# A change to a kernel

A Trainium2 kernel in Tile. Each change is traced through the code before it is run; then its result is given, and at the end why.

## The inputs

From the reference program:

~~~python
D_MODEL = 1024
BATCH = 1
SEQ = 128
DEPTH = 1
DEC_BATCH = 1
DEC_SEQ = 512
PAST_LEN = 128
GRID_W = 64
N_MIXERS = 2
BRANCH_WIDTH = D_MODEL
N_FOURIER_GROUPS = 4
HEAD_DIM = 64
N_HEADS = BRANCH_WIDTH // HEAD_DIM
N_KV_HEADS = 4
GQA_GROUP = N_HEADS // N_KV_HEADS
KV_WIDTH = N_KV_HEADS * HEAD_DIM
WINDOW = 128
BLOCK = 128
ROPE_THETA = 10000.0
EPS = 1e-6
NEG_INF = -1e30
kernel_name = "hybrid_fnet_swa_dit_step"
_drawn_inputs = setup_inputs
def setup_inputs(seed: int = 0) -> dict:
    key = jax.random.key(seed)
    ks = jax.random.split(key, 24)
    f32 = jnp.float32
    D, E = D_MODEL, BRANCH_WIDTH
    nrm = lambda k, shape, s: jax.random.normal(k, shape, f32) * s
    return {
        "x_prompt": nrm(ks[0], (BATCH, SEQ, D), 1.0),
        "x_sample": nrm(ks[1], (DEC_BATCH, DEC_SEQ, D), 1.0),
        "cache_k_l1": nrm(ks[2], (DEC_BATCH, PAST_LEN, N_KV_HEADS, HEAD_DIM), 1.0),
        "cache_v_l1": nrm(ks[3], (DEC_BATCH, PAST_LEN, N_KV_HEADS, HEAD_DIM), 1.0),
        "c": nrm(ks[4], (DEC_BATCH, D), 1.0),
        "c_ctx": nrm(ks[5], (D,), 1.0),
        "norm_w_l0": 1.0 + nrm(ks[6], (D,), 0.02),
        "w_mod_l0": nrm(ks[7], (D, 3 * D), 0.5 * D ** -0.5),
        "b_mod_l0": nrm(ks[8], (3 * D,), 0.02),
        "w_in_l0": nrm(ks[9], (D, 2 * E), D ** -0.5),
        "w_out_l0": nrm(ks[10], (E, D), E ** -0.5),
        "norm_w_l1": 1.0 + nrm(ks[11], (D,), 0.02),
        "w_mod_l1": nrm(ks[12], (D, 3 * D), 0.5 * D ** -0.5),
        "b_mod_l1": nrm(ks[13], (3 * D,), 0.02),
        "w_in_l1": nrm(ks[14], (D, 2 * E + 2 * KV_WIDTH), D ** -0.5),
        "q_norm_w_l1": 1.0 + nrm(ks[15], (HEAD_DIM,), 0.02),
        "k_norm_w_l1": 1.0 + nrm(ks[16], (HEAD_DIM,), 0.02),
        "sink_l1": nrm(ks[17], (N_HEADS,), 0.5),
        "w_out_l1": nrm(ks[18], (E, D), E ** -0.5),
    }
def setup_inputs(seed=0):
    import zlib
    import numpy as np
    out = dict(_drawn_inputs(seed))
    spreads = {}
    factors = {'norm_w_l0': 8.0, 'b_mod_l0': 4.866}
    for name, (base, spread) in spreads.items():
        noise = np.random.default_rng([zlib.crc32(name.encode()), seed]).standard_normal(out[name].shape)
        drawn = base * np.exp(spread * noise) if base else spread * noise
        out[name] = __import__('jax').numpy.asarray(drawn.astype(out[name].dtype))
    for name, factor in factors.items():
        out[name] = (out[name] * factor).astype(out[name].dtype)
    return out
~~~

## The kernel

This version passes the check below. Lines that stand in the diff are not repeated here, as marked.

~~~python
from contextlib import ExitStack
import numpy as np
import concourse.bass as bass
import concourse.tile as tile
from concourse import mybir
from concourse._compat import with_exitstack
F32 = mybir.dt.float32
F32R = mybir.dt.float32r
F16 = mybir.dt.float16
AF = mybir.ActivationFunctionType
ALU = mybir.AluOpType
PSUM = bass.MemoryType.PSUM
P = 128
D = 1024
SL = 512
SC = 128
T = SL + SC
KT = D // P
G = 4
EPS = 1e-6
X_BITS = 8
T_BITS = 23
DESCALE = 2.0 ** -(X_BITS + T_BITS)
BINS = np.concatenate([4 * np.arange(64), 4 * np.arange(64) + 2, 2 * np.arange(128) + 1])
ORDER_L = np.concatenate([BINS, [256], 512 - BINS[1:]])
ORDER_C = np.concatenate([np.arange(64), [64], 128 - np.arange(1, 64)])
ORDER_K = np.concatenate([np.arange(128), [128], 256 - np.arange(1, 128)])
ORDER_E = np.concatenate([256 * g + ORDER_K for g in range(G)])
C_EE, C_EO, C_O0, C_O1, C_CT = 0, 128, 256, 512, 768
# ... lines 30 to 37 stand in the diff
        return np.cos(ang), np.sin(ang)
    s = np.arange(128)
    out = np.zeros((P, C_SEQ))
    c, q = cs(4 * np.arange(64), s, 512)
    q[:, 0] = np.where(s % 2 == 0, 1.0, -1.0)
    out[:, C_EE : C_EE + 128] = np.concatenate([c, q], 1)
    c, q = cs(4 * np.arange(64) + 2, s, 512)
    out[:, C_EO : C_EO + 128] = np.concatenate([c, q], 1)
    for base, at in ((0, C_O0), (128, C_O1)):
        c, q = cs(2 * np.arange(128) + 1, s + base, 512)
        out[:, at : at + 256] = np.concatenate([c, q], 1)
    out *= 2.0**T_BITS / np.sqrt(512 * 256.0)
# ... lines 50 to 56 stand in the diff
    for j in range(2):
        c = 128 * j + np.arange(128)
        ang = 2 * np.pi * ((c[:, None] * k[None, :]) % 256) / 256
        out[:, C_COS + 128 * j : C_COS + 128 * (j + 1)] = np.cos(ang)
        out[:, C_SIN + 128 * j : C_SIN + 128 * (j + 1)] = -np.sin(ang)
    out[:, C_ALT] = np.where(np.arange(128) % 2 == 0, 1.0, -1.0)
    return out.astype(np.float32)
def misc_tables():
# ... lines 65 to 71 stand in the diff
    out[:, C_KV + 1] = 128 / np.sqrt(128 * 256.0)
    return out.astype(np.float32)
# ... lines 74 to 278 stand in the diff
        n = 0
# ... lines 280 to 307 stand in the diff
        nc.vector.tensor_copy(y2[:, 257:512], y1[:, 1:256])
        nc.scalar.copy(y2[0:1, 0:257], pe[0:1, 0:257])
        nc.scalar.copy(y2[0:1, 257:512], pe[0:1, 1:256])
    def channel_context():
# ... lines 312 to 461 stand in the diff
    col = lambda v: f(v).reshape(KT, P).T
    b = f(b_mod)
# ... lines 464 to 472 stand in the diff
                [col(f(c)[0]), col(c_ctx), col(norm_w), col(b[:D]), col(b[D : 2 * D]), col(b[2 * D :])],
                1,
            )
# ... lines 476 to 486 stand in the diff
def kernel(
    x_prompt, x_sample, c, c_ctx, norm_w_l0, w_mod_l0, b_mod_l0, w_in_l0, w_out_l0, **unused
):
    import concourse.bacc as bacc
    from concourse.bass_utils import run_bass_kernel_spmd as run
    arrays = layout(
        x_prompt, x_sample, c, c_ctx, norm_w_l0, w_mod_l0, b_mod_l0, w_in_l0, w_out_l0
    )
    nc = bacc.Bacc("TRN2", target_bir_lowering=False, num_devices=1)
    args, maps = {}, {}
    for name, v in arrays.items():
        maps[f"in_{name}"] = v
        args[name] = nc.dram_tensor(
            f"in_{name}", v.shape, mybir.dt.from_np(v.dtype), kind="ExternalInput"
        ).ap()
    args["out_l"] = nc.dram_tensor("out_l", (D, SL), F32, kind="ExternalOutput").ap()
    args["out_c"] = nc.dram_tensor("out_c", (SC, D), F32, kind="ExternalOutput").ap()
    with tile.TileContext(nc) as tc:
        fourier_step(tc, args)
    r = run(nc, [maps], core_ids=[0]).results[0]
    y_sample = np.empty((1, SL, D), np.float32)
    y_sample[0, ORDER_L] = r["out_l"].T
    y_prompt = np.empty((1, SC, D), np.float32)
    y_prompt[0, ORDER_C] = r["out_c"]
    return y_prompt, y_sample, None, None
~~~

## The check

Each version is built for the chip and then run in the instruction-level simulator with its race detector on. The run must end, and the outputs must be finite and agree with the reference within bounds. A version can fail by a data race, a semaphore race, a deadlock, NaN or inf, wrong values, a read of memory that it has not written, or a refusal by the build. The simulator fills memory that was never written with NaN and refuses most reads of bytes that still belong to an earlier tile. Tile gives a tile its slot at its first write; tiles of one tag take their slots in the order in which the code first writes them, while other ready work may be reordered; a deadlock over slots is found when the kernel is built. The race detector takes semaphore waits and drains, with what follows from them, as order. Queue order serves between TensorE's matmuls and transposes, except in the row-tile case below; on another engine it does not order a compute instruction's write after an earlier compute instruction's read, whatever the distance. It also counts as data races, when nothing orders them, two engines on one PSUM bank and 32-partition quadrant, reads included; two matmuls from different row tiles of one tiling mode into one bank and quadrant; and two Pool instructions in which different Q7 cores both read or both write the same 16 partitions, the cores being counted from each operand's start partition. A wait on an engine's compute instruction covers its earlier compute instructions. Most reads of SBUF or PSUM bytes last written under another tensor's name are refused, padding included.

## Change 1, to the kernel above

~~~diff
--- before.py
+++ after.py
@@ -30,8 +30,8 @@
 C_SEQ = 896
 C_COS, C_SIN, C_ALT = 0, 256, 512
 C_CH = 640
-C_ID, C_SELB, C_SEL, C_KV = 0, 128, 256, 258
-C_MISC = 260
+C_ID, C_SEL, C_KV = 0, 128, 130
+C_MISC = 132
 def seq_tables():
     def cs(bins, rows, n):
         ang = 2 * np.pi * ((rows[:, None] * bins[None, :]) % n) / n
@@ -50,7 +50,7 @@
     c, q = cs(np.arange(64), ORDER_C, 128)
     q[:, 0] = np.where(ORDER_C % 2 == 0, 1.0, -1.0)
     out[:, C_CT : C_CT + 128] = np.concatenate([c, q], 1) * (2.0**T_BITS / np.sqrt(128 * 256.0))
-    return out.astype(np.float32)
+    return out
 def channel_tables():
     out = np.zeros((P, C_CH))
     k = np.arange(128)
@@ -65,7 +65,6 @@
     out = np.zeros((P, C_MISC))
     out[:, C_ID : C_ID + 128] = np.eye(128)
     for j in range(4):
-        out[32 * j + 1, C_SELB : C_SELB + 128] = 1.0
         out[32 * j, C_SEL] = 1.0
         out[32 * j + 1, C_SEL + 1] = 1.0
     out[:, C_KV] = 512 / np.sqrt(512 * 256.0)
@@ -74,205 +73,250 @@
 @with_exitstack
 def fourier_step(ctx: ExitStack, tc: tile.TileContext, a):
     nc = tc.nc
+    ctx.enter_context(tc.manual_schedule())
     const = ctx.enter_context(tc.tile_pool(name="const", bufs=1))
     xpool = ctx.enter_context(tc.tile_pool(name="xpool", bufs=KT))
-    ypool = ctx.enter_context(tc.tile_pool(name="ypool", bufs=1))
-    upool = ctx.enter_context(tc.tile_pool(name="upool", bufs=8))
-    wpool = ctx.enter_context(tc.tile_pool(name="wpool", bufs=4))
-    mpool = ctx.enter_context(tc.tile_pool(name="mpool", bufs=3))
+    wpool = ctx.enter_context(tc.tile_pool(name="wpool", bufs=5))
+    mpool = ctx.enter_context(tc.tile_pool(name="mpool", bufs=4))
     tmp = ctx.enter_context(tc.tile_pool(name="tmp", bufs=2))
-    ps = ctx.enter_context(tc.tile_pool(name="ps", bufs=8, space=PSUM))
-    def bank(name):
-        return ps.tile([P, 512], F32, tag="bank", name=name)
+    acc_ps = ctx.enter_context(tc.tile_pool(name="acc_ps", bufs=1, space=PSUM))
+    side_ps = ctx.enter_context(tc.tile_pool(name="side_ps", bufs=3, space=PSUM))
     p1_cm = tc.tile_pool(name="p1", bufs=1)
     p1 = p1_cm.__enter__()
+    def bank(name):
+        return side_ps.tile([P, 512], F32, tag="side", name=name)
     small = const.tile([P, 6 * KT], F32, name="small")
     misc = const.tile([P, C_MISC], F32, name="misc")
     nc.scalar.dma_start(small, a["small"])
-    seq = p1.tile([P, C_SEQ], F32, name="seq")
-    xn = {}
-    for i in (0, 2, 1, 3):
-        xn[i] = p1.tile([P, D], F32, name=f"xn{i}")
-        nc.sync.dma_start(xn[i], a["x_nat"][i])
-    nc.sync.dma_start(seq, a["seq"])
-    xn[4] = p1.tile([P, D], F32, name="xn4")
-    nc.sync.dma_start(xn[4], a["x_nat"][4])
     nc.scalar.dma_start(misc, a["misc"])
     ident = misc[:, C_ID : C_ID + 128]
     sel = misc[:, C_SEL : C_SEL + 2]
+    H = D // 2
+    xn = [p1.tile([P, D], F32, name=f"xn{i}") for i in range(5)]
+    for i in (0, 2, 1):
+        nc.sync.dma_start(xn[i], a["x_nat"][i])
+    for h in range(2):
+        nc.sync.dma_start(xn[3][:, H * h : H * h + H], a["x_nat"][3][:, H * h : H * h + H])
+    wm = {}
+    def load_mod(k):
+        for q in range(2):
+            wm[k, q] = mpool.tile([P, 4, 256], F32, name=f"wm{k}_{q}", tag="wm")
+            nc.sync.dma_start(wm[k, q], a["w_mod"][k, :, 4 * q : 4 * q + 4, :])
+    load_mod(0)
+    seq_h = const.tile([P, C_SEQ], F16, name="seq_h")
+    seq_l = const.tile([P, C_SEQ], F16, name="seq_l")
+    nc.sync.dma_start(seq_h, a["seq_h"])
+    nc.sync.dma_start(seq_l, a["seq_l"])
+    raw, wsplit = {}, {}
+    def load_piece(n):
+        if n < 48:
+            c, k = divmod(n, KT)
+            src = a["w_in"][c, k] if c < 4 else a["w_out"][c - 4, k]
+            raw[n] = wpool.tile([P, 512], F32, name=f"ws{n}", tag="ws")
+            nc.sync.dma_start(raw[n], src)
+    def split_piece(n):
+        if n < 48:
+            t = raw.pop(n)
+            hi = wpool.tile([P, 512], F32R, name=f"wh{n}", tag="wh")
+            lo = wpool.tile([P, 512], F32R, name=f"wl{n}", tag="wl")
+            nc.scalar.copy(hi, t)
+            nc.vector.tensor_tensor(lo, t, hi, op=ALU.subtract)
+            wsplit[n] = (hi, lo)
+    load_piece(0)
+    load_mod(1)
+    load_piece(1)
+    nc.sync.dma_start(xn[4], a["x_nat"][4])
+    load_piece(2)
+    load_mod(2)
+    mhalf = const.tile([P, 1], F32, name="mhalf")
+    warm = const.tile([P, 1], F32, name="warm")
     cs = const.tile([P, KT, 32], F32, name="cs")
+    b_zero = const.tile([P, 2, 257], F32, name="b_zero")
+    bc_zero = const.tile([P, G, 65], F32, name="bc_zero")
+    nc.gpsimd.memset(mhalf, -0.5)
+    nc.scalar.activation(warm, mhalf, AF.Silu)
     nc.gpsimd.memset(cs, 0.0)
+    nc.gpsimd.memset(b_zero, 0.0)
+    nc.gpsimd.memset(bc_zero, 0.0)
     for j in range(2):
         nc.scalar.activation(cs[:, :, j], small[:, j * KT : (j + 1) * KT], AF.Silu)
     nw = small[:, 2 * KT : 3 * KT]
     b_shift = small[:, 3 * KT : 4 * KT]
-    b_gate = small[:, 5 * KT : 6 * KT]
     b_scale = const.tile([P, KT], F32, name="b_scale")
+    nw2 = const.tile([P, KT], F32, name="nw2")
     nc.gpsimd.tensor_scalar(b_scale, small[:, 4 * KT : 5 * KT], 1.0, None, ALU.add)
-    seq_h = const.tile([P, C_SEQ], F16, name="seq_h")
-    seq_l = const.tile([P, C_SEQ], F16, name="seq_l")
-    nc.scalar.copy(seq_h, seq)
-    nc.vector.tensor_tensor(seq_l, seq, seq_h, op=ALU.subtract)
-    ss = const.tile([P, 5], F32, name="ss")
+    nc.gpsimd.tensor_scalar(nw2, nw, DESCALE, None, ALU.mult)
+    ss = const.tile([P, 6], F32, name="ss")
     r256 = const.tile([P, 5], F32, name="r256")
-    mhalf = const.tile([P, 1], F32, name="mhalf")
-    nc.gpsimd.memset(mhalf, -0.5)
-    for i in (0, 2, 1, 3, 4):
+    c1, c0 = 2.0 ** (-2 * X_BITS) / D, EPS * 2.0 ** (-2 * X_BITS)
+    def square(i, cols, at):
         junk = p1.tile([P, D], mybir.dt.bfloat16, name="junk")
-        nc.scalar.activation(junk, xn[i], AF.Square, accum_out=ss[:, i : i + 1])
+        nc.scalar.activation(junk[:, cols], xn[i][:, cols], AF.Square, accum_out=ss[:, at : at + 1])
+    def rms(i, at, plus=None):
         v = tmp.tile([P, 1], F32, name="v")
         nc.gpsimd.tensor_scalar(
-            v, ss[:, i : i + 1], 2.0 ** (-2 * X_BITS) / D, EPS * 2.0 ** (-2 * X_BITS),
-            ALU.mult, ALU.add,
+            v, ss[:, at : at + 1], c1, c0 if plus is None else plus, ALU.mult, ALU.add
         )
-        nc.gpsimd.tensor_tensor(r256[:, i : i + 1], v, mhalf, op=ALU.pow)
-    H = D // 2
-    fold = {}
-    for h in range(2):
-        cols = slice(H * h, H * (h + 1))
-        x = [xn[i][:, cols] for i in range(5)]
-        r = [r256[:, i : i + 1] for i in range(5)]
-        b, s = [], []
-        for i in range(2):
-            y = p1.tile([P, H], F32, name=f"y{i}")
-            nc.scalar.activation(y, x[i + 2], AF.Identity, scale=r[i + 2])
-            bb = p1.tile([P, H], F32, name=f"b{i}")
-            nc.vector.scalar_tensor_tensor(bb, x[i], r[i], y, ALU.mult, ALU.subtract)
-            nc.vector.scalar_tensor_tensor(y, x[i], r[i], y, ALU.mult, ALU.add)
-            b.append(bb)
-            s.append(y)
-        aa = p1.tile([P, H], F32, name="aa")
-        ab = p1.tile([P, H], F32, name="ab")
-        nc.vector.tensor_tensor(aa, s[0], s[1], op=ALU.add)
-        nc.vector.tensor_tensor(ab, s[0], s[1], op=ALU.subtract)
-        for name, t in (("aa", aa), ("ab", ab), ("b0", b[0]), ("b1", b[1])):
-            hi = p1.tile([P, H], F16, name=f"{name}_h{h}")
-            lo = p1.tile([P, H], F16, name=f"{name}_l{h}")
-            nc.scalar.copy(hi, t)
-            nc.vector.tensor_tensor(lo, t, hi, op=ALU.subtract)
-            fold[name, h] = (hi, lo)
-        hi = p1.tile([P, H], F16, name=f"c_h{h}")
-        lo = p1.tile([P, H], F16, name=f"c_l{h}")
-        nc.scalar.activation(hi, x[4], AF.Identity, scale=r[4])
-        nc.vector.scalar_tensor_tensor(lo, x[4], r[4], hi, ALU.mult, ALU.subtract)
-        fold["c", h] = (hi, lo)
-    def modulate(blk, out):
-        pm = bank(f"pm{blk}")
-        wm = []
-        for q in range(2):
-            t = mpool.tile([P, 4, 256], F32, name="wm", tag="wm")
-            nc.sync.dma_start(t, a["w_mod"][blk, :, 4 * q : 4 * q + 4, :])
-            wm.append(t)
-        for ko in range(KT):
-            j = ko % 4
-            nc.tensor.matmul(
-                pm[32 * j : 32 * j + 32, 0:256], cs[:, ko, :], wm[ko // 4][:, j, :],
-                start=ko < 4, stop=ko >= 4,
-            )
-        part = tmp.tile([P, 256], F32, name="part")
-        nc.vector.tensor_copy(part, pm[:, 0:256])
-        for j in range(2):
-            nc.tensor.matmul(
-                pm[:, 256 + 2 * j : 258 + 2 * j], part[:, 128 * j : 128 * j + 128], sel,
-                start=True, stop=True,
-            )
-        out(pm[:, 256:260], part)
-    am = const.tile([P, KT, 2], F32, name="am")
+        if i is not None:
+            nc.gpsimd.tensor_tensor(r256[:, i : i + 1], v, mhalf, op=ALU.pow)
+        return v
+    fold = {
+        n: [p1.tile([P, D], F16, name=f"{n}_{q}") for q in "hl"] for n in ("aa", "ab", "b0", "b1", "c")
+    }
+    part = {n: p1.tile([P, H], F32, name=n) for n in ("y0", "y1", "b0", "b1", "s0", "s1", "aa", "ab")}
+    def at_half(c0, c1):
+        return slice(c0 % H, c0 % H + c1 - c0)
+    def fold_pair(i, c0, c1, early=False):
+        to, of = at_half(c0, c1), slice(c0, c1)
+        y, b, s = (part[n][:, to] for n in (f"y{i}", f"b{i}", f"s{i}"))
+        r = r256[:, i : i + 1]
+        r2 = r256[:, i + 2 : i + 3]
+        if early:
+            nc.vector.tensor_scalar(y, xn[i + 2][:, of], r2, None, ALU.mult)
+        else:
+            nc.scalar.activation(y, xn[i + 2][:, of], AF.Identity, scale=r2)
+        nc.vector.scalar_tensor_tensor(s, xn[i][:, of], r, y, ALU.mult, ALU.add)
+        nc.vector.scalar_tensor_tensor(b, xn[i][:, of], r, y, ALU.mult, ALU.subtract)
+    def fold_split(n, c0, c1):
+        to, of = at_half(c0, c1), slice(c0, c1)
+        hi, lo = fold[n]
+        nc.scalar.copy(hi[:, of], part[n][:, to])
+        nc.vector.tensor_tensor(lo[:, of], part[n][:, to], hi[:, of], op=ALU.subtract)
+    def fold_ctx(c0, c1):
+        hi, lo = (x[:, c0:c1] for x in fold["c"])
+        r = r256[:, 4:5]
+        nc.scalar.activation(hi, xn[4][:, c0:c1], AF.Identity, scale=r)
+        nc.vector.scalar_tensor_tensor(lo, xn[4][:, c0:c1], r, hi, ALU.mult, ALU.subtract)
+    def fold_rest(c0, c1):
+        to = at_half(c0, c1)
+        s0, s1, aa, ab = (part[n][:, to] for n in ("s0", "s1", "aa", "ab"))
+        nc.vector.tensor_tensor(aa, s0, s1, op=ALU.add)
+        nc.vector.tensor_tensor(ab, s0, s1, op=ALU.subtract)
+        for n in ("b0", "b1", "aa", "ab"):
+            fold_split(n, c0, c1)
     sh = const.tile([P, KT, 2], F32, name="sh")
     a2 = const.tile([P, KT, 2], F32, name="a2")
     a8 = const.tile([P, KT, 2], F32, name="a8")
     sh2 = const.tile([P, KT, 2], F32, name="sh2")
+    mods = {}
+    def modulate(k):
+        pm = bank(f"pm{k}")
+        for ko in range(KT):
+            j = ko % 4
+            nc.tensor.matmul(
+                pm[32 * j : 32 * j + 32, 0:256], cs[:, ko, :], wm[k, ko // 4][:, j, :],
+                start=ko < 4, stop=ko >= 4,
+            )
+        t = tmp.tile([P, 256], F32, name="part")
+        nc.scalar.copy(t, pm[:, 0:256])
+        mods[k] = (pm, t)
     def scale_shift(k):
-        def out(m, part):
-            nc.vector.tensor_scalar(
-                am[:, k, :], m[:, 0:2], b_scale[:, k : k + 1], nw[:, k : k + 1],
-                ALU.add, ALU.mult,
-            )
-            nc.vector.tensor_scalar(
-                sh[:, k, :], m[:, 2:4], b_shift[:, k : k + 1], None, ALU.add
-            )
-            nc.gpsimd.tensor_scalar(a2[:, k, :], am[:, k, :], DESCALE, None, ALU.mult)
-            nc.gpsimd.tensor_scalar(a8[:, k, :], am[:, k, :], 2.0**-X_BITS, None, ALU.mult)
-            nc.gpsimd.tensor_tensor(
-                sh2[:, k, :], sh[:, k, :], misc[:, C_KV : C_KV + 2], op=ALU.mult
-            )
-        return out
-    gate = const.tile([P, KT, 2], F32, name="gate")
-    def piece(src, name):
-        t = wpool.tile([P, 512], F32, name=f"{name}_s", tag="ws", bufs=3)
-        nc.sync.dma_start(t, src)
-        hi = wpool.tile([P, 512], F32R, name=f"{name}_h", tag="wh")
-        lo = wpool.tile([P, 512], F32R, name=f"{name}_l", tag="wl")
-        nc.scalar.copy(hi, t)
-        nc.vector.tensor_tensor(lo, t, hi, op=ALU.subtract)
-        return hi, lo
-    def products(acc, accc, w, act, k):
-        (wh, wl), (xh, xl) = w, act
-        three = ((wh, xh), (wh, xl), (wl, xh))
-        for f in range(4):
-            for n, (w_, x_) in enumerate(three):
-                nc.tensor.matmul(
-                    acc[f], w_[:, 128 * f : 128 * f + 128], x_[:, 0:SL],
-                    start=k == 0 and n == 0, stop=k == KT - 1 and n == 2,
-                )
-        for n, (w_, x_) in enumerate(three):
+        pm, t = mods.pop(k)
+        m = pm[:, 256:260]
+        for j in range(2):
             nc.tensor.matmul(
-                accc, x_[:, SL:T], w_, start=k == 0 and n == 0, stop=k == KT - 1 and n == 2
-            )
-    xs = [None] * KT
-    ctx_ps = [None, None]
-    def sequence(k):
-        h, kk = k // 4, slice(128 * (k % 4), 128 * (k % 4) + 128)
-        pl = bank(f"pl{k}")
-        view = pl.rearrange("p (q n) -> p q n", q=2)
-        jobs = [
-            ("aa", C_EE, view[:, :, 0:64], 128, True, True),
-            ("ab", C_EO, view[:, :, 64:128], 128, True, True),
-            ("b0", C_O0, view[:, :, 128:256], 256, True, False),
-            ("b1", C_O1, view[:, :, 128:256], 256, False, True),
-        ]
-        if k % 4 == 0:
-            ctx_ps[h] = bank(f"pc{h}")
-        pc = ctx_ps[h][:, kk]
-        jobs.append(("c", C_CT, pc, 128, True, True))
+                m[:, 2 * j : 2 * j + 2], t[:, 128 * j : 128 * j + 128], sel, start=True, stop=True
+            )
+        nc.vector.tensor_scalar(
+            a2[:, k, :], m[:, 0:2], b_scale[:, k : k + 1], nw2[:, k : k + 1], ALU.add, ALU.mult
+        )
+        nc.vector.tensor_scalar(sh[:, k, :], m[:, 2:4], b_shift[:, k : k + 1], None, ALU.add)
+        nc.vector.scalar_tensor_tensor(
+            sh2[:, k, :], m[:, 2:4], b_shift[:, k : k + 1], misc[:, C_KV : C_KV + 2], ALU.add, ALU.mult
+        )
+    xs, seqs = {}, {}
+    ctx_ps = {}
+    def seq_products(k, jobs):
+        kk = slice(P * k, P * k + P)
         for name, at, out, width, first, last in jobs:
-            hi, lo = fold[name, h]
+            hi, lo = fold[name]
             tb = slice(at, at + width)
             for n, (x_, t_) in enumerate(((hi, seq_h), (hi, seq_l), (lo, seq_h))):
                 nc.tensor.matmul(
-                    out, x_[:, kk], t_[:, tb],
-                    start=first and n == 0, stop=last and n == 2,
+                    out, x_[:, kk], t_[:, tb], start=first and n == 0, stop=last and n == 2
                 )
+    def sequence(k):
+        pl = bank(f"pl{k}")
+        view = pl.rearrange("p (q n) -> p q n", q=2)
+        seq_products(
+            k,
+            [
+                ("b0", C_O0, view[:, :, 128:256], 256, True, False),
+                ("b1", C_O1, view[:, :, 128:256], 256, False, True),
+                ("aa", C_EE, view[:, :, 0:64], 128, True, True),
+                ("ab", C_EO, view[:, :, 64:128], 128, True, True),
+            ],
+        )
+        seqs[k] = pl
+    def evacuate(k):
         xh = xpool.tile([P, T], F32R, name=f"xh{k}", tag="ah")
         xl = xpool.tile([P, T], F32R, name=f"xl{k}", tag="al")
-        for j, (src, cols) in enumerate(((pl, slice(0, SL)), (pc, slice(SL, T)))):
-            s = a2[:, k, j : j + 1]
-            x0 = tmp.tile([P, 1], F32, name="x0")
-            nc.vector.tensor_scalar(x0, src[:, 0:1], s, sh2[:, k, j : j + 1], ALU.mult, ALU.add)
-            nc.scalar.activation(xh[:, cols], src, AF.Identity, scale=s)
-            nc.vector.scalar_tensor_tensor(xl[:, cols], src, s, xh[:, cols], ALU.mult, ALU.subtract)
-            c0 = cols.start
-            nc.gpsimd.tensor_copy(xh[:, c0 : c0 + 1], x0)
-            nc.gpsimd.tensor_tensor(xl[:, c0 : c0 + 1], x0, xh[:, c0 : c0 + 1], op=ALU.subtract)
         xs[k] = (xh, xl)
-    cht = {}
-    def channel_consts():
-        ch = p1.tile([P, C_CH], F32, name="ch")
-        nc.scalar.dma_start(ch, a["ch"])
-        hi = const.tile([P, C_CH], F32R, name="ch_h")
-        lo = const.tile([P, C_SIN + 256], F32R, name="ch_l")
-        nc.scalar.copy(hi, ch)
-        nc.vector.tensor_tensor(lo, ch[:, 0:512], hi[:, 0:512], op=ALU.subtract)
-        cht["h"], cht["l"] = hi, lo
-    y_l = [ypool.tile([P, SL], F32, name=f"yl{e}") for e in range(KT)]
-    y_c = ypool.tile([P, KT, SC], F32, name="yc")
-    uc_h = ypool.tile([P, KT, SC], F32R, name="uc_h")
-    uc_l = ypool.tile([P, KT, SC], F32R, name="uc_l")
+        modulated(k, 0, seqs.pop(k), 0)
+    def sequence_ctx(k):
+        pc = bank(f"pc{k}")
+        seq_products(k, [("c", C_CT, pc[:, 0:128], 128, True, True)])
+        modulated(k, 1, pc[:, 0:128], SL)
+    def modulated(k, j, src, c0):
+        xh, xl = xs[k]
+        c1 = c0 + src.shape[-1]
+        s = a2[:, k, j : j + 1]
+        x0 = tmp.tile([P, 1], F32, name="x0")
+        nc.vector.tensor_scalar(x0, src[:, 0:1], s, sh2[:, k, j : j + 1], ALU.mult, ALU.add)
+        rest = slice(c0 + 1, c1)
+        nc.scalar.activation(xh[:, rest], src[:, 1:], AF.Identity, scale=s)
+        nc.vector.scalar_tensor_tensor(
+            xl[:, rest], src[:, 1:], s, xh[:, rest], ALU.mult, ALU.subtract
+        )
+        nc.gpsimd.tensor_copy(xh[:, c0 : c0 + 1], x0)
+        nc.gpsimd.tensor_tensor(xl[:, c0 : c0 + 1], x0, xh[:, c0 : c0 + 1], op=ALU.subtract)
+    accs = {}
+    def chunk(c):
+        if c not in accs:
+            accs[c] = [acc_ps.tile([P, 512], F32, name=f"acc{c}_{f}", tag=f"acc{f}") for f in range(5)]
+        return accs[c]
+    def three(n, act):
+        (wh, wl), (xh, xl) = wsplit[n], act
+        return ((wh, xh), (wl, xh), (wh, xl))
+    def product(n, f, act, cols=slice(0, SL)):
+        c, k = divmod(n, KT)
+        acc = chunk(c)[f][:, cols]
+        for i, (w_, x_) in enumerate(three(n, act)):
+            nc.tensor.matmul(
+                acc, w_[:, P * f : P * f + P], x_[:, cols],
+                start=k == 0 and i == 0, stop=k == KT - 1 and i == 2,
+            )
+    def product_ctx(n, act):
+        c, k = divmod(n, KT)
+        acc = chunk(c)[4]
+        for i, (w_, x_) in enumerate(three(n, act)):
+            nc.tensor.matmul(
+                acc, x_[:, SL:T], w_, start=k == 0 and i == 0, stop=k == KT - 1 and i == 2
+            )
+    ch_h = const.tile([P, C_CH], F32R, name="ch_h")
+    ch_l = const.tile([P, C_SIN + 256], F32R, name="ch_l")
+    chs = {}
+    def load_channel_tables():
+        chs["raw"] = p1.tile([P, C_CH], F32, name="ch")
+        nc.sync.dma_start(chs["raw"], a["ch"])
+    def split_channel_tables():
+        t = chs.pop("raw")
+        nc.scalar.copy(ch_h, t)
+        nc.vector.tensor_tensor(ch_l, t[:, 0:512], ch_h[:, 0:512], op=ALU.subtract)
+    late = {}
+    def open_late():
+        p1_cm.__exit__(None, None, None)
+        p2 = ctx.enter_context(tc.tile_pool(name="p2", bufs=KT))
+        late["xt"] = late["u"] = p2
+        late["yl"] = [p2.tile([P, SL], F32, name=f"yl{e}", tag="y") for e in range(KT)]
+        late["yc"] = p2.tile([P, KT, SC], F32, name="yc", bufs=1)
+        late["uch"] = p2.tile([P, KT, SC], F32R, name="uc_h", bufs=1)
+        late["ucl"] = p2.tile([P, KT, SC], F32R, name="uc_l", bufs=1)
     def three_by_two(out, at, uh, ul):
         n = 0
         for j in range(2):
             tb = slice(at + 128 * j, at + 128 * j + 128)
-            for t_, u_ in ((cht["h"], uh), (cht["h"], ul), (cht["l"], uh)):
+            for t_, u_ in ((ch_h, uh), (ch_h, ul), (ch_l, uh)):
                 nc.tensor.matmul(out, t_[:, tb], u_[j], start=n == 0, stop=n == 5)
                 n += 1
     def alternate(out, uh, ul):
@@ -280,28 +324,28 @@
         for j in range(2):
             for u_ in (uh, ul):
                 nc.tensor.matmul(
-                    out, cht["h"][:, C_ALT : C_ALT + 128], u_[j], start=n == 0, stop=n == 3
+                    out, ch_h[:, C_ALT : C_ALT + 128], u_[j], start=n == 0, stop=n == 3
                 )
                 n += 1
-    def split_bank(src, name):
-        hi = upool.tile([P, SL], F32R, name=f"{name}_h", tag="u")
-        lo = upool.tile([P, SL], F32R, name=f"{name}_l", tag="u")
-        nc.scalar.copy(hi, src)
-        nc.vector.tensor_tensor(lo, src, hi, op=ALU.subtract)
-        return hi, lo
-    b_zero = const.tile([P, 2, 257], F32, name="b_zero")
-    bc_zero = const.tile([P, G, 65], F32, name="bc_zero")
-    nc.gpsimd.memset(b_zero, 0.0)
-    nc.gpsimd.memset(bc_zero, 0.0)
-    def channel_latent(g, u):
+    us = {}
+    def split_u(c):
+        for f in range(4):
+            src = accs[c][f]
+            hi = late["u"].tile([P, SL], F32R, name=f"uh{c}_{f}", tag="u")
+            lo = late["u"].tile([P, SL], F32R, name=f"ul{c}_{f}", tag="u")
+            nc.scalar.copy(hi, src)
+            nc.vector.tensor_tensor(lo, src, hi, op=ALU.subtract)
+            us[4 * c + f] = (hi, lo)
+    def channel_latent(g):
         pa, pb, pe = bank(f"pa{g}"), bank(f"pb{g}"), bank(f"pe{g}")
+        u = [us.pop(2 * g), us.pop(2 * g + 1)]
         uh, ul = [x[0] for x in u], [x[1] for x in u]
         three_by_two(pb[:, 0:256], C_SIN, [x[:, 256:512] for x in uh], [x[:, 256:512] for x in ul])
         three_by_two(pa[:, 0:258], C_COS, [x[:, 0:258] for x in uh], [x[:, 0:258] for x in ul])
         alternate(pe[:, 0:258], [x[:, 0:258] for x in uh], [x[:, 0:258] for x in ul])
         bs = b_zero[:, g % 2, :]
         nc.scalar.copy(bs[:, 1:256], pb[:, 1:256])
-        y1, y2 = y_l[2 * g], y_l[2 * g + 1]
+        y1, y2 = late["yl"][2 * g], late["yl"][2 * g + 1]
         nc.vector.tensor_tensor(y1[:, 0:257], pa[:, 0:257], bs, op=ALU.add)
         nc.vector.tensor_tensor(y2[:, 0:257], pa[:, 0:257], bs, op=ALU.subtract)
         nc.vector.tensor_copy(y1[:, 257:512], y2[:, 1:256])
@@ -312,150 +356,262 @@
         pa, pb, pe = bank("pac"), bank("pbc"), bank("pec")
         va, ve = (x[:, 0 : 66 * G].rearrange("p (g n) -> p g n", g=G) for x in (pa, pe))
         vb = pb[:, 0 : 64 * G].rearrange("p (g n) -> p g n", g=G)
-        uh, ul = ([x[:, j::2, :] for j in range(2)] for x in (uc_h, uc_l))
+        uh, ul = ([x[:, j::2, :] for j in range(2)] for x in (late["uch"], late["ucl"]))
         three_by_two(vb, C_SIN, [x[:, :, 64:128] for x in uh], [x[:, :, 64:128] for x in ul])
         three_by_two(va, C_COS, [x[:, :, 0:66] for x in uh], [x[:, :, 0:66] for x in ul])
         alternate(ve, [x[:, :, 0:66] for x in uh], [x[:, :, 0:66] for x in ul])
         nc.scalar.copy(bc_zero[:, :, 1:64], vb[:, :, 1:64])
-        y1, y2 = y_c[:, 0::2, :], y_c[:, 1::2, :]
+        y1, y2 = late["yc"][:, 0::2, :], late["yc"][:, 1::2, :]
         nc.vector.tensor_tensor(y1[:, :, 0:65], va[:, :, 0:65], bc_zero, op=ALU.add)
         nc.vector.tensor_tensor(y2[:, :, 0:65], va[:, :, 0:65], bc_zero, op=ALU.subtract)
         nc.vector.tensor_copy(y1[:, :, 65:128], y2[:, :, 1:64])
         nc.vector.tensor_copy(y2[:, :, 65:128], y1[:, :, 1:64])
         nc.scalar.copy(y2[0:1, :, 0:65], ve[0:1, :, 0:65])
         nc.scalar.copy(y2[0:1, :, 65:128], ve[0:1, :, 1:64])
-    def turn(src, name):
-        t = tmp.tile([P, 512], F32, name=f"{name}_t", tag="t", bufs=4)
-        nc.scalar.copy(t, src)
-        pt = bank(f"{name}_p")
+    turned = {}
+    def turn_copy(c):
+        turned[c] = tmp.tile([P, 512], F32, name=f"turn{c}", tag="t", bufs=4)
+        nc.scalar.copy(turned[c], accs[c][4])
+    def turn(c):
+        pt, t = bank(f"turned{c}"), turned.pop(c)
         for e in range(4):
             nc.tensor.transpose(pt[:, 128 * e : 128 * e + 128], t[:, 128 * e : 128 * e + 128], ident)
         return pt
+    def turn_u(c):
+        view = turn(c).rearrange("p (e n) -> p e n", e=4)
+        hi, lo = (x[:, 4 * c : 4 * c + 4, :] for x in (late["uch"], late["ucl"]))
+        nc.scalar.copy(hi, view)
+        nc.vector.tensor_tensor(lo, view, hi, op=ALU.subtract)
+    rb = const.tile([P, T], F32, name="rb")
+    xt, hs = {}, {}
+    def spread_rms(i):
+        pr = bank(f"pr{i}")
+        for j in range(4 * i, min(4 * i + 4, 5)):
+            nc.tensor.matmul(
+                pr[:, P * (j % 4) : P * (j % 4) + P],
+                r256[:, j : j + 1].to_broadcast([P, P]), ident, start=True, stop=True,
+            )
+        if i == 0:
+            rt = tmp.tile([P, T], F32, name="rt", tag="t", bufs=4)
+            nc.scalar.copy(rt[:, 0:SL], pr)
+            for at, src in (
+                (0, rt[:, 0:256:4]), (64, rt[:, 2:256:4]), (128, rt[:, 1:256:2]),
+                (256, rt[:, 256:257]), (257, rt[:, 508:256:-4]), (320, rt[:, 510:256:-4]),
+                (384, rt[:, 511:256:-2]),
+            ):
+                nc.gpsimd.tensor_copy(rb[:, at : at + src.shape[-1]], src)
+        else:
+            nc.scalar.copy(rb[:, SL:T], pr[:, 0:P])
+    def load_tokens(k):
+        xt[k] = late["xt"].tile([P, T], F32, name=f"xt{k}", tag="xt")
+        nc.sync.dma_start(xt[k], a["x_t"][k])
+    def plain(k):
+        hh = xpool.tile([P, T], F32R, name=f"hh{k}", tag="ah")
+        hl = xpool.tile([P, T], F32R, name=f"hl{k}", tag="al")
+        t1 = tmp.tile([P, T], F32, name="t1", tag="t", bufs=4)
+        for j, cols in enumerate((slice(0, SL), slice(SL, T))):
+            s, b = a8[:, k, j : j + 1], sh[:, k, j : j + 1]
+            nc.vector.scalar_tensor_tensor(
+                t1[:, cols], xt[k][:, cols], s, rb[:, cols], ALU.mult, ALU.mult
+            )
+            nc.scalar.activation(hh[:, cols], t1[:, cols], AF.Identity, bias=b)
+            nc.vector.scalar_tensor_tensor(
+                hl[:, cols], t1[:, cols], b, hh[:, cols], ALU.add, ALU.subtract
+            )
+        hs[k] = (hh, hl)
+    ys, zs = {}, {}
+    def silu_z(c):
+        for f in range(4):
+            zs[f] = tmp.tile([P, SL], F32, name=f"z{f}", tag="t", bufs=4)
+            nc.scalar.activation(zs[f], accs[c][f], AF.Silu)
+    def mix(c, f):
+        y = late["yl"][4 * (c - 2) + f]
+        nc.vector.tensor_tensor(y, y, zs[f], op=ALU.mult)
+    def mix_ctx(c):
+        pt = turn(c)
+        zc = tmp.tile([P, 4, SC], F32, name="zc", tag="zc", bufs=1)
+        nc.scalar.activation(zc.rearrange("p e n -> p (e n)"), pt, AF.Silu)
+        y = late["yc"][:, 4 * (c - 2) : 4 * (c - 2) + 4, :]
+        nc.vector.tensor_tensor(y, y, zc, op=ALU.mult)
+    def split_y(e):
+        yh = xpool.tile([P, T], F32R, name=f"yh{e}", tag="ah")
+        yl = xpool.tile([P, T], F32R, name=f"yl{e}", tag="al")
+        for src, cols in ((late["yl"][e], slice(0, SL)), (late["yc"][:, e, :], slice(SL, T))):
+            nc.scalar.copy(yh[:, cols], src)
+            nc.vector.tensor_tensor(yl[:, cols], src, yh[:, cols], op=ALU.subtract)
+        ys[e] = (yh, yl)
+    gate = const.tile([P, KT], F32, name="gate")
+    ones = const.tile([P, P], F32, name="ones")
+    nc.gpsimd.memset(ones, 1.0)
+    gacc, xc, wg = {}, {}, {}
+    def load_gate(ko):
+        wg[ko] = mpool.tile([P, D], F32, name=f"wg{ko}", tag="wm")
+        nc.sync.dma_start(wg[ko], a["w_gate"][ko])
+    def gate_products(ko):
+        w = wg.pop(ko)
+        if ko == 0:
+            for n in range(2):
+                for j in range(2):
+                    gacc[j, n] = late["u"].tile([P, 512], F32, name=f"gacc{j}{n}", tag="u")
+                    nc.gpsimd.memset(gacc[j, n], 0.0)
+                    nc.sync.dma_start(gacc[j, n][0:1, :], a["b_gate"][:, 512 * n : 512 * n + 512])
+                xc[n] = late["u"].tile([P, 512], F32, name=f"xc{n}", tag="u")
+                nc.sync.dma_start(xc[n], a["x_nat"][4][:, 512 * n : 512 * n + 512])
+        for n in range(2):
+            for j in range(2):
+                t = gacc[j, n]
+                nc.vector.scalar_tensor_tensor(
+                    t, w[:, 512 * n : 512 * n + 512], cs[:, ko, j : j + 1], t, ALU.mult, ALU.add
+                )
+    gb = {}
+    def gates():
+        pg = bank("pg")
+        for d in range(KT):
+            nc.tensor.matmul(
+                pg[:, d : d + 1], gacc[0, d // 4][:, P * (d % 4) : P * (d % 4) + P], ones[:, 0:1],
+                start=True, stop=True,
+            )
+        nc.vector.tensor_copy(gate, pg[:, 0:KT])
+        for n in range(2):
+            pb = bank(f"pgb{n}")
+            nc.tensor.matmul(pb, ones, gacc[1, n], start=True, stop=True)
+            gb[n] = late["u"].tile([P, 512], F32, name=f"gb{n}", tag="u")
+            nc.scalar.copy(gb[n], pb)
+    def finish(c, f, cols=slice(0, SL)):
+        d = 4 * (c - 4) + f
+        w = cols.stop - cols.start
+        o = tmp.tile([P, SL], F32, name="o", tag="t", bufs=4)
+        nc.vector.scalar_tensor_tensor(
+            o[:, 0:w], accs[c][f][:, cols], gate[:, d : d + 1], xt[d][:, cols], ALU.mult, ALU.add
+        )
+        nc.sync.dma_start(a["out_l"][P * d : P * d + P, cols], o[:, 0:w])
+    def finish_ctx(c):
+        o = tmp.tile([P, 512], F32, name="oc", tag="t", bufs=4)
+        nc.vector.tensor_tensor(o, accs[c][4], gb[c - 4], op=ALU.mult)
+        nc.vector.tensor_tensor(o, o, xc[c - 4], op=ALU.add)
+        nc.sync.dma_start(a["out_c"][:, 512 * (c - 4) : 512 * (c - 4) + 512], o)
+    whole = slice(0, D)
+    square(0, whole, 0)
+    rms(0, 0)
+    square(2, whole, 2)
+    rms(2, 2)
+    square(1, whole, 1)
+    rms(1, 1)
+    square(3, slice(0, H), 3)
+    v3 = rms(None, 3)
+    square(3, slice(H, D), 5)
+    rms(3, 5, v3)
+    fold_pair(0, 0, H, True)
+    fold_pair(1, 0, P, True)
+    fold_rest(0, P)
+    spread_rms(0)
+    modulate(0)
+    split_piece(0)
+    sequence(0)
+    scale_shift(0)
+    evacuate(0)
+    fold_pair(1, P, H)
+    fold_rest(P, 2 * P)
+    hooks = {}
+    def at(n, i, fn, *args):
+        hooks.setdefault((n, i), []).append((fn, args))
+    def fold_tile(k):
+        c0, c1 = P * k, P * k + P
+        if c0 >= H:
+            fold_pair(0, c0, c1)
+            fold_pair(1, c0, c1)
+        fold_rest(c0, c1)
+    for n in range(48):
+        at(n, 0, load_piece, n + 3 if n < 8 else n + 4)
+        if n == 8:
+            at(n, 0, load_piece, 11)
+        if n + 3 < KT:
+            at(n, 0, load_mod, n + 3)
+        if n == 0:
+            at(n, 2, split_piece, 1)
+        elif n < 7:
+            at(n, 0, split_piece, n + 1)
+        elif n == 7:
+            at(n, 0, split_piece, 8)
+            at(n, 1, split_piece, 9)
+        else:
+            at(n, 1, split_piece, n + 2)
+    at(1, 4, sequence_ctx, 0)
+    at(1, 4, sequence_ctx, 1)
+    for k in range(KT):
+        n = k - 1
+        if n >= 0:
+            at(n, 2, modulate, k)
+            at(n, 2, sequence, k)
+            at(n, 2, scale_shift, k)
+            at(n, 2, evacuate, k)
+        if n >= 1:
+            at(n, 4, sequence_ctx, k)
+        if k >= 2:
+            at(k - 2, 2, fold_tile, k)
+        at(max(k, 1), 4, lambda k: product_ctx(k, xs[k]), k)
+    at(0, 3, square, 4, whole, 4)
+    at(0, 3, rms, 4, 4)
+    at(0, 3, fold_ctx, 0, H)
+    at(1, 3, fold_ctx, H, D)
+    at(2, 5, spread_rms, 1)
+    def plain_scale():
+        nc.gpsimd.tensor_scalar(a8, a2, 2.0**-X_BITS / DESCALE, None, ALU.mult)
+    at(3, 0, load_channel_tables)
+    at(5, 5, split_channel_tables)
+    at(6, 5, open_late)
+    at(7, 5, plain_scale)
+    for k in range(KT):
+        at(7 + k, 5, load_tokens, k)
+        at(9 + k, 2, plain, k)
     for c in range(2):
-        acc = [bank(f"u{c}_{f}") for f in range(4)]
-        accc = bank(f"uc{c}")
-        for k in range(KT):
-            if c == 0:
-                modulate(k, scale_shift(k))
-                sequence(k)
-            w = piece(a["w_in"][c, k], f"wu{c}_{k}")
-            products(acc, accc, w, xs[k], k)
-        if c == 0:
-            channel_consts()
-        u = [split_bank(acc[f], f"u{c}{f}") for f in range(4)]
-        for g in range(2):
-            channel_latent(2 * c + g, u[2 * g : 2 * g + 2])
-        pt = turn(accc, f"uc{c}")
-        view = pt.rearrange("p (e n) -> p e n", e=4)
-        nc.scalar.copy(uc_h[:, 4 * c : 4 * c + 4, :], view)
-        nc.vector.tensor_tensor(
-            uc_l[:, 4 * c : 4 * c + 4, :], view, uc_h[:, 4 * c : 4 * c + 4, :], op=ALU.subtract
-        )
-        if c == 0:
-            p1_cm.__exit__(None, None, None)
-            p2_cm = tc.tile_pool(name="p2", bufs=KT)
-            p2 = ctx.enter_context(p2_cm)
-            rb = const.tile([P, T], F32, name="rb")
-            pr = [bank("pr0"), bank("pr1")]
-            for i in range(5):
-                nc.tensor.matmul(
-                    pr[i // 4][:, 128 * (i % 4) : 128 * (i % 4) + 128],
-                    r256[:, i : i + 1].to_broadcast([P, P]), ident, start=True, stop=True,
-                )
-            p = pr[0]
-            nc.scalar.copy(rb[:, 0:64], p[:, 0:256:4])
-            nc.scalar.copy(rb[:, 64:128], p[:, 2:256:4])
-            nc.scalar.copy(rb[:, 128:256], p[:, 1:256:2])
-            nc.scalar.copy(rb[:, 256:257], p[:, 256:257])
-            nc.scalar.copy(rb[:, 257:320], p[:, 508:256:-4])
-            nc.scalar.copy(rb[:, 320:384], p[:, 510:256:-4])
-            nc.scalar.copy(rb[:, 384:512], p[:, 511:256:-2])
-            nc.scalar.copy(rb[:, SL:T], pr[1][:, 0:128])
-            hs, xt = [], []
-            for k in range(KT):
-                x_ = p2.tile([P, T], F32, name=f"xt{k}", tag="xt")
-                nc.sync.dma_start(x_, a["x_t"][k])
-                hh = p2.tile([P, T], F32R, name=f"hh{k}", tag="hh")
-                hl = p2.tile([P, T], F32R, name=f"hl{k}", tag="hl")
-                t1 = tmp.tile([P, T], F32, name="t1", tag="t", bufs=4)
-                for j, cols in enumerate((slice(0, SL), slice(SL, T))):
-                    s, b = a8[:, k, j : j + 1], sh[:, k, j : j + 1]
-                    nc.vector.scalar_tensor_tensor(
-                        t1[:, cols], x_[:, cols], s, rb[:, cols], ALU.mult, ALU.mult
-                    )
-                    nc.scalar.activation(hh[:, cols], t1[:, cols], AF.Identity, bias=b)
-                    nc.vector.scalar_tensor_tensor(
-                        hl[:, cols], t1[:, cols], b, hh[:, cols], ALU.add, ALU.subtract
-                    )
-                hs.append((hh, hl))
-                xt.append(x_)
-    channel_context()
-    ys = [None] * KT
-    for c in range(2):
-        acc = [bank(f"z{c}_{f}") for f in range(4)]
-        accc = bank(f"zc{c}")
-        for k in range(KT):
-            w = piece(a["w_in"][2 + c, k], f"wz{c}_{k}")
-            products(acc, accc, w, hs[k], k)
-        pt = turn(accc, f"zc{c}")
-        zc = tmp.tile([P, 4, SC], F32, name="zc", tag="t", bufs=4)
-        nc.scalar.activation(zc.rearrange("p e n -> p (e n)"), pt, AF.Silu)
-        nc.vector.tensor_tensor(
-            y_c[:, 4 * c : 4 * c + 4, :], y_c[:, 4 * c : 4 * c + 4, :], zc, op=ALU.mult
-        )
+        n = 8 * c + 8
+        at(n, 0, split_u, c)
+        at(n, 0, turn_copy, c)
+        at(n, 3, turn_u, c)
+        at(n + 1, 2, channel_latent, 2 * c)
+        at(n + 2, 2, channel_latent, 2 * c + 1)
+    at(19, 2, channel_context)
+    for ko in range(KT):
+        at(17 + ko, 5, load_gate, ko)
+        at(19 + ko, 3, gate_products, ko)
+    at(30, 2, gates)
+    for c in (2, 3):
+        n = 8 * c + 8
+        at(n, 0, silu_z, c)
+        at(n, 0, turn_copy, c)
         for f in range(4):
-            e = 4 * c + f
-            z = tmp.tile([P, SL], F32, name="z", tag="t", bufs=4)
-            nc.scalar.activation(z, acc[f], AF.Silu)
-            nc.vector.tensor_tensor(y_l[e], y_l[e], z, op=ALU.mult)
-            yh = xpool.tile([P, T], F32R, name=f"yh{e}", tag="ah")
-            yl = xpool.tile([P, T], F32R, name=f"yl{e}", tag="al")
-            nc.scalar.copy(yh[:, 0:SL], y_l[e])
-            nc.vector.tensor_tensor(yl[:, 0:SL], y_l[e], yh[:, 0:SL], op=ALU.subtract)
-            nc.scalar.copy(yh[:, SL:T], y_c[:, e, :])
-            nc.vector.tensor_tensor(yl[:, SL:T], y_c[:, e, :], yh[:, SL:T], op=ALU.subtract)
-            ys[e] = (yh, yl)
-        if c == 0:
-            gb = [upool.tile([P, 512], F32, name=f"gb{n}", tag="u") for n in range(2)]
-            bg = [upool.tile([P, 512], F32, name=f"bg{n}", tag="u") for n in range(2)]
-            xc = [upool.tile([P, 512], F32, name=f"xc{n}", tag="u") for n in range(2)]
-            for n in range(2):
-                cols = slice(512 * n, 512 * n + 512)
-                nc.sync.dma_start(bg[n], a["b_gate"][:, cols].to_broadcast([P, 512]))
-                nc.sync.dma_start(xc[n], a["x_nat"][4][:, cols])
-            for blk in range(4):
-                def out(m, part, blk=blk):
-                    for j in range(2):
-                        nc.vector.tensor_scalar(
-                            gate[:, 2 * blk + j, :], m[:, 2 * j : 2 * j + 2],
-                            b_gate[:, 2 * blk + j : 2 * blk + j + 1], None, ALU.add,
-                        )
-                    pg = bank(f"pg{blk}")
-                    nc.tensor.matmul(
-                        pg[:, 0:256], misc[:, C_SELB : C_SELB + 128], part, start=True, stop=True
-                    )
-                    cols = slice(256 * (blk % 2), 256 * (blk % 2) + 256)
-                    nc.vector.tensor_tensor(
-                        gb[blk // 2][:, cols], pg[:, 0:256], bg[blk // 2][:, cols], op=ALU.add
-                    )
-                modulate(KT + blk, out)
-    for c in range(2):
-        acc = [bank(f"o{c}_{f}") for f in range(4)]
-        accc = bank(f"oc{c}")
-        for e in range(KT):
-            w = piece(a["w_out"][c, e], f"wo{c}_{e}")
-            products(acc, accc, w, ys[e], e)
-        for f in range(4):
-            d = 4 * c + f
-            o = tmp.tile([P, SL], F32, name="o", tag="t", bufs=4)
-            nc.vector.scalar_tensor_tensor(
-                o, acc[f], gate[:, d, 0:1], xt[d][:, 0:SL], ALU.mult, ALU.add
-            )
-            nc.sync.dma_start(a["out_l"][128 * d : 128 * d + 128, :], o)
-        o = tmp.tile([P, 512], F32, name="oc", tag="t", bufs=4)
-        nc.vector.tensor_tensor(o, accc, gb[c], op=ALU.mult)
-        nc.vector.tensor_tensor(o, o, xc[c], op=ALU.add)
-        nc.sync.dma_start(a["out_c"][:, 512 * c : 512 * c + 512], o)
+            at(n, 1, mix, c, f)
+            at(n + 1 + f, 0, split_y, 4 * (c - 2) + f)
+        at(n, 3, mix_ctx, c)
+    for f in range(4):
+        at(40, 0, finish, 4, f)
+    at(40, 0, finish_ctx, 4)
+    def run(n, i):
+        for fn, args in hooks.get((n, i), ()):
+            fn(*args)
+    acts = {0: xs, 1: xs, 2: hs, 3: hs, 4: ys, 5: ys}
+    for n in range(44):
+        c, k = divmod(n, KT)
+        for i in range(5):
+            run(n, i)
+            if i < 4:
+                product(n, i, acts[c][k])
+        if c:
+            product_ctx(n, acts[c][k])
+        run(n, 5)
+    last = range(44, 48)
+    for n in last:
+        if n in raw:
+            split_piece(n)
+    for n in last:
+        product_ctx(n, ys[n % KT])
+    finish_ctx(5)
+    for f in range(4):
+        for cols in (slice(0, SL),) if f < 3 else (slice(0, SL // 2), slice(SL // 2, SL)):
+            for n in last:
+                product(n, f, ys[n % KT], cols)
+            finish(5, f, cols)
 def layout(x_prompt, x_sample, c, c_ctx, norm_w, w_mod, b_mod, w_in, w_out):
     f = lambda v: np.asarray(v)
     xs, xp = f(x_sample)[0], f(x_prompt)[0][ORDER_C]
@@ -464,9 +620,10 @@
     wm = f(w_mod).reshape(KT, P, 3, D)
     ss = np.stack([wm[:, :, 1], wm[:, :, 0]], 2).reshape(KT, P, 2, KT, P)
     ss = ss.transpose(3, 1, 0, 2, 4).reshape(KT, P, KT, 2 * P)
-    gt = wm[:, :, 2].reshape(KT, P, 4, 256).transpose(2, 1, 0, 3)
     order_in = np.concatenate([np.arange(D), D + ORDER_E])
     cat = np.ascontiguousarray
+    seq = seq_tables()
+    seq_h = seq.astype(np.float16)
     return {
         "small": cat(
             np.concatenate(
@@ -476,11 +633,13 @@
         ),
         "x_nat": cat(np.concatenate([xs, xp]).reshape(5, P, D)),
         "x_t": cat(np.concatenate([xs[ORDER_L], xp]).T.reshape(KT, P, T)),
-        "w_mod": cat(np.concatenate([ss, gt])),
+        "w_mod": cat(ss),
+        "w_gate": cat(wm[:, :, 2]),
         "b_gate": cat(b[2 * D :].reshape(1, D)),
         "w_in": cat(f(w_in)[:, order_in].reshape(KT, P, 4, 512).transpose(2, 0, 1, 3)),
         "w_out": cat(f(w_out)[ORDER_E].reshape(KT, P, 2, 512).transpose(2, 0, 1, 3)),
-        "seq": seq_tables(),
+        "seq_h": seq_h,
+        "seq_l": (seq - seq_h).astype(np.float16),
         "ch": channel_tables(),
         "misc": misc_tables(),
     }
~~~

### Trace

1. Hunks in order.
- Constants: `C_SELB` goes, `C_MISC` is 132, and `seq_tables` returns float64.
- Body: `tc.manual_schedule()` is entered. PSUM becomes five `acc` tags with one buffer each plus `side` with three.
- Loads: `wm` has 4 slots, `ws`/`wh`/`wl` have 5, and `seq_h`/`seq_l` arrive from DRAM.
- Front end: the square of `xn3` and the folds are cut into column pieces; `modulate` and `sequence` are split into separate helpers.
- Late half: `p2` holds `y`, `u`, `xt`, `yc`, `uc_h` and `uc_l`. `turn` is split into `turn_copy` and `turn`. Gates move to VectorE partial sums.
- Driver: a `hooks` table keyed by (n, i) interleaves helpers with 48 weight pieces.
- `layout`: `w_gate`, `seq_h` and `seq_l` are new.

2. Space. PSUM is 5 + 3 = 8 banks, which is all of them. SBUF outside p1/p2 is about 16.6 KB const, 40,960 xpool, 30,720 wpool, 16,384 mpool and 14.4 KB tmp, near 119 KB. p1 adds about 62 KB and p2 65,536 bytes. Either total lies well below the roughly 208 KiB that the Trainium skill's SBUF page gives. Closed.

3. Tables and numbers. `seq` peaks at 2^23/sqrt(32768), about 46,341, inside fp16. `a8` is `a2` times 2^-8/DESCALE, which restores the old value. `v3` carries ss3*c1 + c0, and the second half adds ss5*c1. `C_KV` 130:132 fits `C_MISC`. For the gates, `gacc` starts at 0 with the bias in row 0; `ones` sums over partitions, with j = 0 feeding `gate` and j = 1 feeding `gb`. Closed.

4. Who writes the folds before `sequence` reads them? `fold_rest(0, P)` precedes `sequence(0)`, and `fold_rest(P, 2 * P)` precedes `sequence(1)` at (0,2). `fold_tile(k)` at (k-2,2) precedes `sequence(k)` at (k-1,2). For k = 4 it reuses `part` columns 0:128, already consumed. `fold_ctx` at (0,3) and (1,3) precedes the context products at (1,4). Is any p1 tile used after `open_late` at (6,5)? The last uses are `sequence(7)` at (6,2) and `sequence_ctx(7)` at (6,4). Closed.

5. Accumulator banks. `accs[0]` is read by `split_u` and `turn_copy` at (8,0), before product 8 writes the same tags. (16,0) is alike; (24,0) and (32,0) use `silu_z` and `turn_copy`; (40,0) uses `finish` and `finish_ctx`. In the last chunk f = 3 is done in halves: VectorE reads columns 0:256 of a bank whose other half TensorE still has to write. Both belong to one tensor, and Tile serializes a same-bank pair of two engines. The `start` covered the whole bank at n = 40, so on the chip the halves only add. Closed as to order.

6. `side` banks. `pm0`, `pl0`, then `scale_shift(0)` back into `pm0`: `pm1` takes the bank of `pr0`, and `pl1` follows the readers of `pm0`. `channel_latent` holds three at once, and every earlier bank has its readers traced already. `gates` uses three. No write to a `side` bank waits on a later reader.

7. Weight slots. `load_piece` writes 0..10, then 12, then 11 at n = 8, since `n + 4` is registered before `at(n, 0, load_piece, 11)`. Piece 11 is split at (9,1) and 12 at (10,1); five slots cover this. For `wh`, the split of n + 2 at (n,1) takes the slot of n - 3, whose products are traced. At the end 44..47 are live, four of five. Closed.

8. `wm`: `load_mod(2)` is traced before `modulate(0)`, with four slots already holding mods 0 and 1. Does it hang? The DMA sits on the sync queue. `modulate(0)` on TensorE needs `xn0`..`xn3` and mod 0, all issued earlier on sync. `load_mod(n + 3)` at (n,0) waits for `modulate(n + 1)` at (n,2), whose own tiles came earlier. With an independent order per engine this only stalls sync. Closed on that reading.

9. `u`, `xt` and `ah`: `split_u(1)` at (16,0) follows `channel_latent(1)` at (10,2). Six gate tiles at (19,3) follow `channel_latent(3)` at (18,2), and `gb` fills the remaining two. `plain(k)` at (9+k,2) follows the last use of `xs[k]` at n = 8+k. `split_y(f)` at (25+f,0) follows the use of `hs[f]` at 24+f. Closed.

10. Tag `"t"`, `bufs=4`, shared by `rt`, `turn`, `t1`, `z`, `o`. At (24,0) the hooks run `silu_z(2)`, then `turn_copy(2)`. `silu_z` writes `zs[0]`..`zs[3]`, four tiles, filling all four slots. `turned[c] = tmp.tile([P, 512], F32, name=f"turn{c}", tag="t", bufs=4)` is the fifth. Its `nc.scalar.copy` needs a `z` slot to come free, and the only reader of a `z` is `mix`, at (24,1). Is this only a stall?

11. Follow the queues. The n-loop registered `at(n, 1, split_piece, n + 2)` before the later loop registered `mix`, so (24,1) runs `split_piece(26)` first and then `mix(2, 0)`.
- ScalarE order: four Silu, copy to `turn2`, copy `hi` for piece 26.
- VectorE order: `lo` for piece 26, which reads that `hi`, then `mix(2, 0)`.

The `turn2` copy waits for `mix(2, 0)`. `mix(2, 0)` stands behind `lo` 26 on VectorE. `lo` 26 waits for `hi` 26, which stands behind the `turn2` copy on ScalarE. That is a closed cycle if each engine keeps code order. At (32,0) and (32,1) it repeats with piece 34.

12. Can anything break it? An order free to lift `hi` 26 above the blocked copy, or `mix` above `lo` 26, would. The kernel enters `tc.manual_schedule()`, whose body is not shown; its name and the hook table indicate that code order is kept. The Trainium skill's PSUM page says the ScalarE and VectorE queues are strict FIFO, so once issued in that order the hardware cannot pass the blocked copy either. No fifth `t` slot exists, and the older `t1` tiles do not help because `z` already took all four.

13. Remaining: the `o` tiles at (40,0) are five on four slots, but each `finish` ends in its own DMA out, traced before the next tile, so the fifth waits only on earlier work. `zc` has its own tag.

14. Weighing: data flow and space hold. The fault met first is the slot cycle on `"t"` at n = 24, certain if code order per engine is kept and avoidable only by reordering. A stricter reading of manual order would stop even earlier, at `load_mod(2)`, with the same kind of failure. The forecast is a deadlock over slots found at build. What remains uncertain is how far manual scheduling still permits reordering.

Verdict before the run: it deadlocks (chance of passing: 30 in 100).

### Result

The version deadlocked.

~~~text
DeadlockException: Deadlock detected!
Tile turn2_1600 (needed by I-1601, InstTensorCopy from kernel.py::374) is waiting for a slot of tag 't' of pool 'tmp' (bufs=4); all of that tag's slots are held by z0_1592, z1_1594, z2_1596, z3_1598.
Tile ws31_1706 (needed by I-1707, InstDMACopy from kernel.py::116) is waiting for a slot of tag 'ws' of pool 'wpool' (bufs=5); all of that tag's slots are held by ws26_1536, ws27_1563, ws28_1590, ws29_1644, ws30_1675.
If the tiles on a line above must be live at the same time, raise bufs= for their tag or give some of them another tag.
  line 663, in kernel: with tile.TileContext(nc) as tc:
~~~

## Why change 1 failed

Another version passed the same check. Against the failing version (the hunks that bear on the fault; 10 others are left out):

~~~diff
--- before.py
+++ after.py
@@ -370,7 +371,7 @@
         nc.scalar.copy(y2[0:1, :, 65:128], ve[0:1, :, 1:64])
     turned = {}
     def turn_copy(c):
-        turned[c] = tmp.tile([P, 512], F32, name=f"turn{c}", tag="t", bufs=4)
+        turned[c] = tmp.tile([P, 512], F32, name=f"turn{c}", tag="turn")
         nc.scalar.copy(turned[c], accs[c][4])
     def turn(c):
         pt, t = bank(f"turned{c}"), turned.pop(c)
@@ -429,7 +430,7 @@
         nc.vector.tensor_tensor(y, y, zs[f], op=ALU.mult)
     def mix_ctx(c):
         pt = turn(c)
-        zc = tmp.tile([P, 4, SC], F32, name="zc", tag="zc", bufs=1)
+        zc = tmp.tile([P, 4, SC], F32, name="zc", tag="turn")
         nc.scalar.activation(zc.rearrange("p e n -> p (e n)"), pt, AF.Silu)
         y = late["yc"][:, 4 * (c - 2) : 4 * (c - 2) + 4, :]
         nc.vector.tensor_tensor(y, y, zc, op=ALU.mult)
~~~

At n = 24, hook 0, `silu_z` writes `z0` to `z3`, taking all four slots of tag `"t"`. `turn_copy` follows and asks for a fifth: `tmp.tile([P, 512], F32, name=f"turn{c}", tag="t", bufs=4)`. The only reader of a `z` is `mix`, which is traced at hook 1, after `split_piece(26)`.

The likely closing of the cycle, under `tc.manual_schedule()`: the copy into `turn2` blocks ScalarE, and `nc.scalar.copy(hi, t)` for piece 26 is behind it. VectorE's `lo` for 26 waits on that `hi`, and `mix(2, 0)` is behind that `lo`. The message names the first line's holders, not these pairs.

The second line fits: `ws26` is still held because its split cannot run. `ws26` to `ws30` fill five slots, so `ws31` waits.

The rule comes from the message: a tile waits until one of its tag's slots is released, and here none can be.

The repair gives `turn_copy` the tag `"turn"`, so the copy into `turn2` no longer needs a `z` slot. `zc` moves to the same tag, which has the pool's two buffers. This cures the cycle; it does not merely silence the check.

On a chip. The build stops while the instructions are being ordered, so no program exists and nothing reaches a chip.

The trace in hindsight. Steps 10 to 12 decided it, and the message confirms the four `z` holders and the waiting `turn2`. Step 12 rested on a guess that manual scheduling keeps code order; the result fits it.

Step 7's order and count hold: the products of 43 are traced before 46 and 47 are split, and those two splits take the slots of 41 and 42.

Step 14's doubt about an earlier stop at `load_mod(2)` is settled for the build: the message does not list a `wm` tile. Step 5's half-bank read was not reached, so this run does not test it.

To carry over. When tiles are moved onto a shared tag under a manual order, count the tiles written before the first reader of any of them, and follow what each engine has queued ahead of that reader.
